# A change to a kernel

A Trainium2 kernel in Tile. Each change is traced through the code before it is run; then its result is given, and at the end why.

## The inputs

From the reference program:

~~~python
D_MODEL = 1024
BATCH = 1
SEQ = 512
DEPTH = 1
GRID_W = 64
CTX_LEN = 256
RMS_EPS = 1e-6
SSD_HEAD_DIM = 64
SSD_WIDTH = D_MODEL
SSD_HEADS = SSD_WIDTH // SSD_HEAD_DIM
SSD_GROUPS = 2
SSD_STATE = 128
SSD_CONV = 3
SSD_CHUNK = 128
SSD_XBC = SSD_WIDTH + 2 * SSD_GROUPS * SSD_STATE
POOL_WINDOWS = (2, 4, 8, 16)
POOL_WIDTH = D_MODEL // 2
POOL_GROUP_DIM = POOL_WIDTH // len(POOL_WINDOWS)
NA_HEAD_DIM = 64
NA_WIDTH = D_MODEL // 2
NA_HEADS = NA_WIDTH // NA_HEAD_DIM
NA_KH = 8
NA_KW = 16
MIX_WIDTH = SSD_WIDTH + POOL_WIDTH + NA_WIDTH
IN_WIDTH = SSD_WIDTH + SSD_XBC + 2 * SSD_HEADS + POOL_WIDTH + 3 * NA_WIDTH
PEER_HEADS = 8
PEER_NKEYS = 128
PEER_EXPERTS = PEER_NKEYS * PEER_NKEYS
PEER_QDIM = 256
PEER_TOPK = 16
PEER_BLOCK = 128
kernel_name = 'hybrid_ssd_pool_natten_peer_dit'
_drawn_inputs = setup_inputs
def setup_inputs(seed: int = 0) -> dict:
    key = jax.random.key(seed)
    ks = jax.random.split(key, 24)
    L, D = DEPTH, D_MODEL
    nrm = lambda k, shape, s: jax.random.normal(k, shape, jnp.float32) * s
    dt0 = jnp.exp(jax.random.uniform(ks[9], (L, 2, SSD_HEADS), jnp.float32, math.log(1e-3), math.log(1e-1)))
    dt_bias = dt0 + jnp.log(-jnp.expm1(-dt0))
    return {
        'x': nrm(ks[0], (BATCH, SEQ, D), 1.0),
        'c': nrm(ks[1], (BATCH, D), 1.0),
        'ctx': nrm(ks[2], (BATCH, CTX_LEN, D), 1.0),
        'c_ctx': nrm(ks[3], (D,), 0.5),
        'ada_w': nrm(ks[4], (L, D, 6 * D), 0.5 * D ** -0.5),
        'ada_b': nrm(ks[5], (L, 6 * D), 0.01),
        'norm1_g': 1.0 + nrm(ks[6], (L, D), 0.01),
        'w_in': nrm(ks[7], (L, D, IN_WIDTH), D ** -0.5),
        'conv_w': nrm(ks[8], (L, SSD_CONV, SSD_XBC), SSD_CONV ** -0.5),
        'conv_b': nrm(ks[10], (L, SSD_XBC), 0.01),
        'a_log': jnp.log(jax.random.uniform(ks[11], (L, 2, SSD_HEADS), jnp.float32, 1.0, 16.0)),
        'dt_bias': dt_bias,
        'd_skip': 1.0 + nrm(ks[12], (L, SSD_HEADS), 0.1),
        'ssd_norm_g': 1.0 + nrm(ks[13], (L, SSD_WIDTH), 0.01),
        'pool_w': nrm(ks[14], (L, len(POOL_WINDOWS), POOL_GROUP_DIM, POOL_GROUP_DIM), POOL_GROUP_DIM ** -0.5),
        'pool_scale': 1.0 + nrm(ks[15], (L, POOL_WIDTH), 0.1),
        'na_rpb': nrm(ks[16], (L, NA_HEADS, 2 * NA_KH - 1, 2 * NA_KW - 1), 0.02),
        'w_out': nrm(ks[17], (L, MIX_WIDTH, D), MIX_WIDTH ** -0.5),
        'norm2_g': 1.0 + nrm(ks[18], (L, D), 0.01),
        'peer_wq': nrm(ks[19], (L, D, PEER_HEADS * PEER_QDIM), D ** -0.5),
        'peer_keys': nrm(ks[20], (L, PEER_HEADS, 2, PEER_NKEYS, PEER_QDIM // 2), (PEER_QDIM // 2) ** -0.5),
        'peer_u': nrm(ks[21], (L, PEER_EXPERTS, D), D ** -0.5),
        'peer_v': nrm(ks[22], (L, PEER_EXPERTS, D), PEER_TOPK ** -0.5),
        'final_g': 1.0 + nrm(ks[23], (D,), 0.01),
    }
def setup_inputs(seed=0):
    import zlib
    import numpy as np
    out = dict(_drawn_inputs(seed))
    spreads = {}
    factors = {'ctx': 3.932,
     'c_ctx': 3.865,
     'ada_b': 5.026,
     'norm1_g': 8.0,
     'conv_b': 64.0,
     'd_skip': 47.216,
     'ssd_norm_g': 64.0,
     'pool_scale': 3.921,
     'na_rpb': 64.0,
     'norm2_g': 64.0,
     'final_g': 34.655}
    for name, (base, spread) in spreads.items():
        noise = np.random.default_rng([zlib.crc32(name.encode()), seed]).standard_normal(out[name].shape)
        drawn = base * np.exp(spread * noise) if base else spread * noise
        out[name] = __import__('jax').numpy.asarray(drawn.astype(out[name].dtype))
    for name, factor in factors.items():
        out[name] = (out[name] * factor).astype(out[name].dtype)
    return out
~~~

## The kernel

This version passes the check below. Parts that the changes do not touch are left out, as marked.

~~~python
import numpy as np
from contextlib import ExitStack
import concourse.bass as bass
import concourse.tile as tile
from concourse import mybir
F32 = mybir.dt.float32
F32R = mybir.dt.float32r
F16 = mybir.dt.float16
I32 = mybir.dt.int32
U32 = mybir.dt.uint32
AF = mybir.ActivationFunctionType
ALU = mybir.AluOpType
AX = mybir.AxisListType
PSUM = bass.MemoryType.PSUM
P = 128
D = 1024
KB = D // P
SEQ = 512
CTX = 256
NTOK = SEQ + CTX
NX = SEQ // P
# ... lines 22 to 28 left out
TD = 384
TQ = 32
NQ = TD // TQ
# ... lines 32 to 126 left out
def build(tc, A, out, dbg=None):
    nc = tc.nc
    V, S, G, PE = nc.vector, nc.scalar, nc.gpsimd, nc.tensor
# ... lines 130 to 136 left out
        def sb(self, name, bufs=1, side="left"):
            with tc.using_default_side(side):
                return self.st.enter_context(tc.tile_pool(name=name, bufs=bufs))
        def ps(self, name, bufs=1, side="left"):
# ... lines 141 to 144 left out
    def split(hi, lo, full, eng=None, lows=None):
        S.activation(hi, full, AF.Copy)
# ... lines 147 to 193 left out
    epsc = pers.tile([P, 1], F32, name="epsc")
    V.memset(epsc, EPS)
# ... lines 196 to 205 left out
    gd_d = tc.dram_tile([NQ, P, P, TQ], F32, name="gd_d")
    act_d = tc.dram_tile([len(AHEAD), P, TD], F32, name="act_d")
    mod_d = tc.dram_tile([2, 4, 512], F32, name="mod_d")
    def rstd_of(pool, ssq, n, width):
        std = pool.tile([P, n], F32, name="std")
        S.activation(std, ssq, AF.Sqrt, bias=epsc, scale=1.0 / width)
        r = pool.tile([P, n], F32, name="rstd")
        V.reciprocal(r, std)
        return r
    wsp = Pools()
    ws = Stream()
    ws.extend(wsp, "G", 3, 2, "left")
# ... lines 218 to 253 left out
    for t in range(NT):
        src = A["x"][t * P:(t + 1) * P, :] if t < NX else A["ctx"][(t - NX) * P:(t - NX + 1) * P, :]
# ... lines 256 to 258 left out
    S.activation(a1.tile([P, 1], F32, name="warm"), epsc, AF.Sqrt)
    ssq = a1.tile([P, NT], F32, name="ssq")
    def x_norm(t):
        S.activation(xT[:, :, t * P:(t + 1) * P], xin[t].rearrange("p (k c) -> p k c", k=KB), AF.Square, accum_out=ssq[:, t:t + 1])
        r = rstd_of(a1, ssq[:, t:t + 1], 1, D)
        V.tensor_scalar(xin[t], xin[t], r, None, ALU.mult)
    def x_T(t):
        for q4 in range(2):
# ... lines 267 to 273 left out
            else:
                S.activation(dst, pt, AF.Copy)
    slots = [xsn[:, t, :] for t in range(NT)] + [ap.rearrange("p a b -> p (a b)")[:, 0:1024] for ap in (Bn, BT, CT)]
# ... lines 277 to 301 left out
    def a_mod(q):
# ... lines 303 to 308 left out
        ks = slice(2 * q, 2 * q + 2)
        mt = mod1T[:, ks]
        bias = colv[:, 76:92].rearrange("p (k s) -> p k s", s=2)[:, ks].unsqueeze(3).broadcast_to([P, 2, 2, 2])
        V.tensor_tensor(mt, pv[:, 1], bias, ALU.add)
# ... lines 313 to 315 left out
    def u_high(kb):
        uf = a1.tile([P, NTOK], F32, name="uf", bufs=2)
        for cond, cs in ((0, slice(0, SEQ)), (1, slice(SEQ, NTOK))):
            V.tensor_scalar(uf[:, cs], xT[:, kb, cs], sc1T[:, kb, cond:cond + 1], mod1T[:, kb, 0, cond:cond + 1], ALU.mult, ALU.add)
        ulow[kb] = []
        split(uh[:, kb, :], ul[:, kb, :], uf[:, :SEQ], G, ulow[kb])
# ... lines 322 to 376 left out
    def projC(c0):
        accs = [psG.tile([P, 512], F32, name="acc") for _ in range(NT - NX)]
# ... lines 379 to 388 left out
    def ada_bank(bank, pool):
# ... lines 390 to 392 left out
        for k in range(KB):
            n = (bank - 1) * KB + k
            for jj in range(2):
# ... lines 396 to 398 left out
                if jj == 0 and bank == 1:
                    S.activation(w if k else dst, w, AF.Copy, scale=ck)
                    if k:
                        G.tensor_tensor(dst, dst, w, ALU.add)
# ... lines 403 to 439 left out
    def dt_part():
# ... lines 441 to 454 left out
        S.activation(dts[:, :SEQ], pds[0], AF.Copy)
        S.activation(dts[:, SEQ:], pds[1], AF.Copy)
# ... lines 457 to 466 left out
        S.activation(t1, t1, AF.Exp, scale=-1.0)
        V.tensor_scalar(t2, t1, 2.0, None, ALU.add)
        V.reciprocal(t2, t2)
# ... lines 470 to 482 left out
    for cb in range(12):
# ... lines 484 to 487 left out
        S.activation(xp[:, 1:513], px, AF.Copy)
        n = SEQ
        if cb < 10:
            S.activation(xp[:, 515:771], pc[:, :CTX], AF.Copy)
# ... lines 492 to 511 left out
        S.activation(dst[:, 4:6, :], pt[:, 0:2, :], AF.Copy)
# ... lines 513 to 523 left out
    def pool_out(b, src, dst):
        pp = psG.tile([P, 512], F32, name="acc")
        PE.matmul(pp, pw[:, b, :], src[:, 8:520], start=True, stop=True)
        S.activation(dst[:, 8:520], pp, AF.Copy, scale=pscale[:, b:b + 1])
        nc.scalar.dma_start(mix_d[8 + b], dst[:, 8:520])
    for b in range(4):
# ... lines 530 to 534 left out
        G.memset(pl[:, 0:8], 0.0)
        G.memset(pl[:, 520:528], 0.0)
        S.activation(pl[:, 8:520], px, AF.Copy)
        a, bb = pl2.tile([P, LP], F32, name="pa"), pl2.tile([P, LP], F32, name="pb")
        G.tensor_tensor(a[:, 1:528], pl[:, 0:527], pl[:, 1:528], ALU.add)
        cur, nxt = a, bb
        for w in WINDOWS[1:b + 1]:
            d, lo = w // 4, w // 2
            G.tensor_tensor(nxt[:, lo:LP - lo], cur[:, lo - d:LP - lo - d], cur[:, lo + d:LP - lo + d], ALU.add)
            cur, nxt = nxt, cur
        G.tensor_tensor(nxt[:, 8:520], cur[:, 8:520], pcnt, ALU.mult)
        G.tensor_tensor(nxt[:, 8:520], nxt[:, 8:520], pl[:, 8:520], ALU.subtract)
# ... lines 547 to 549 left out
    for b in range(4):
        px, pc = projT(A["w_in"][:, K0 + b * P:K0 + (b + 1) * P])
        S.activation(kT[:, b, :SEQ], px, AF.Copy)
        S.activation(kT[:, b, SEQ:], pc[:, :CTX], AF.Copy, scale=-1.0)
# ... lines 554 to 592 left out
    def z_out(part, t):
        zt = m2.tile([P, 512], F32, name="ztl")
        S.activation(zt, zacc.pop(t), AF.Copy)
# ... lines 596 to 604 left out
    def q_out(b):
        S.activation(qT[:, b, :].rearrange("p (g r c) -> p r g c", g=4, c=16),
                     zacc.pop(b).rearrange("p (r g c) -> p r g c", g=4, c=16), AF.Copy, scale=HD ** -0.5)
# ... lines 608 to 657 left out
    def half_of(g):
        return slice(g * 512, (g + 1) * 512), slice(g * 8, (g + 1) * 8)
    SB = m1.tile([P, 4, D], F32, name="SB")
    st, tmp = {}, {}
    def st_in(i, c, w, g):
        gs, hs = half_of(g)
        tmp[i, g] = m2.tile([P, 512], F32, name="xd", bufs=1)
        V.tensor_tensor(hv(tmp[i, g]), hv(xsn[:, c, gs]), hbc(w[:, c, hs]), ALU.mult)
    def st_mm(i, prev, c, to, nxt, g):
        gs, hs = half_of(g)
# ... lines 668 to 671 left out
        if prev is not None:
            V.tensor_tensor(hv(st[nxt][:, gs]), hv(st[prev][:, gs]), hbc(to[:, c, hs]), ALU.mult)
        tmp[i, g] = ps
    def st_add(i, prev, nxt, g):
        gs, hs = half_of(g)
        ps = tmp.pop((i, g))
        if prev is None:
            S.activation(st[nxt][:, gs], ps, AF.Copy)
# ... lines 680 to 691 left out
    def c_mm(c):
        ct = slice(c * P, (c + 1) * P)
# ... lines 694 to 702 left out
    def u_in(c, u):
        g, hs = u // 2, slice(u * 4, u * 4 + 4)
        ms = []
        for d, msk in enumerate((U_in, L_in)):
            ms.append(m2.tile([P, 4, P], F32, name=f"ms{d}"))
            V.tensor_tensor(ms[d], mb(msk), hb(an[:, d, c, hs]), ALU.mult)
        t1 = m2.tile([P, 4, P], F32, name="t1", bufs=3)
        t2 = m2.tile([P, 4, P], F32, name="t2")
        for d, (t, tri) in enumerate(((t1, "U"), (t2, "L"))):
            for j in range(4):
                S.activation(t[:, j, :], cbm[g, tri], AF.Copy, scale=dtn[:, d, c, u * 4 + j:u * 4 + j + 1])
# ... lines 714 to 737 left out
    def y_init(c):
        ys[c] = m2.tile([P, D], F32, name="y") if c < 2 else xsn[:, c + 2, :]
        G.tensor_tensor(hv(ys[c]), hv(xsn[:, c, :]), hbc(rowv[:, 64:80]), ALU.mult)
    def o_mm(c, g, d):
        gs, hs = half_of(g)
        offp[c, g, d] = psM.tile([P, 512], F32, name="mm")
        PE.matmul(offp[c, g, d], CT[:, g, c * P:(c + 1) * P], st[d, c][:, gs], start=True, stop=True)
    def o_add(c, g, d):
        gs, hs = half_of(g)
        yt = m2.tile([P, 512], F32, name="ytmp")
        V.tensor_tensor(hv(yt), hv(offp.pop((c, g, d))), hbc((inF if d == "f" else inB)[:, c, hs]), ALU.mult)
        G.tensor_tensor(ys[c][:, gs], ys[c][:, gs], yt, ALU.add)
    def y_add(c, g):
        gs, hs = half_of(g)
# ... lines 752 to 756 left out
            zts[c, g] = m2.tile([P, 4, P], F32, name=nm, **({"bufs": 3} if nm == "t1" else {})).rearrange("p a b -> p (a b)")
# ... lines 758 to 761 left out
    def f_gate(c):
        if "yraw" in dbg:
            nc.sync.dma_start(dbg["yraw"][c * P:(c + 1) * P, :], ys[c])
        for g in range(2):
            gs, hs = half_of(g)
            G.tensor_tensor(ys[c][:, gs], ys[c][:, gs], zts[c, g], ALU.mult)
    def f_square(c):
        fin[c] = m2.tile([P, 2], F32, name="ysq")
        for g in range(2):
            gs, hs = half_of(g)
            S.activation(zts.pop((c, g)), ys[c][:, gs], AF.Square, accum_out=fin[c][:, g:g + 1])
    def f_norm(c):
        sq = fin[c]
        V.tensor_tensor(sq[:, 0:1], sq[:, 0:1], sq[:, 1:2], ALU.add)
        rs = rstd_of(m2, sq[:, 0:1], 1, D)
        V.tensor_scalar(ys[c], ys[c], rs, None, ALU.mult)
# ... lines 778 to 783 left out
    def f_out(c, q4):
        ft = ys[c][:, q4 * 512:(q4 + 1) * 512].rearrange("p (a b) -> p a b", a=4)
        b4 = slice(q4 * 4, q4 * 4 + 4)
# ... lines 787 to 804 left out
    for c in range(4):
# ... lines 806 to 817 left out
        at(f0 + 2, f_norm, c)
# ... lines 819 to 839 left out
    def i_high(i):
# ... lines 841 to 844 left out
        elif kind == "p":
            ks = slice(2 * n - 8, 2 * n - 6)
            split(mix["h"][:, ks, :].rearrange("p k t -> p (k t)"), mix["l"][:, ks, :].rearrange("p k t -> p (k t)"), raw, G if n == 4 else None, ilows)
        else:
            ts_ = slice(n * P, (n + 1) * P)
# ... lines 850 to 854 left out
    warm = m1.tile([P, 1], F32, name="warm")
# ... lines 856 to 861 left out
    at(57, S.activation, warm, epsc, AF.Exp)
# ... lines 863 to 881 left out
    def a_scores(m):
        hp, g, _ = units[2 * m]
        sps = [psS.tile([P, 512], F32, name="sps") for _ in range(2)]
        for lat in (True, False):
            for hh in range(2):
                hr = slice(64 * hh, 64 * hh + 64)
                ks = (kT[hr, hp, :SEQ].rearrange("p (r c) -> p r c", c=64)[:, :, KCOL[g]:KCOL[g] + 32] if lat
                      else kT[hr, hp, SEQ:])
                PE.matmul(sps[hh][:, 0:256] if lat else sps[hh][:, 256:512], qT[hr, hp, g * P:(g + 1) * P], ks,
# ... lines 891 to 899 left out
    def a_exp(n):
# ... lines 901 to 903 left out
        S.activation(pr, sps, AF.Exp, scale=-1.0, bias=mn[:, 1:2], accum_out=sm[:, 0:1])
        au[n] = (pr, sm)
    def a_norm(n):
        pr, sm = au[n]
        V.reciprocal(sm[:, 1:2], sm[:, 0:1])
        (G if n % 2 else V).tensor_scalar(pr, pr, sm[:, 1:2], None, ALU.mult)
# ... lines 910 to 916 left out
    def a_copy(n):
        pT = nat.tile([P, 4, P], F32, name="pT")
        S.activation(pT, au[n], AF.Copy)
# ... lines 920 to 968 left out
    h = o1.tile([P, NX, D], F32, name="h")
# ... lines 970 to 998 left out
    def o_first(low):
        for t in range(NX):
            ts_ = slice(t * P, (t + 1) * P)
# ... lines 1002 to 1013 left out
    for j, kk in enumerate((5, 0, 1, 2, 3)):
        for t in range(NX):
            at(O0 + 6 + (4 * j + t) * 61 // 19, o_part, kk, t)
    for t in range(NX):
# ... lines 1018 to 1045 left out
    ssq = o2.tile([P, NX, 2], F32, name="ssq2")
# ... lines 1047 to 1050 left out
    def out_end(t, half, acc):
        hs = slice(half * 512, (half + 1) * 512)
        tmp = o2.tile([P, 512], F32, name="otmp", bufs=2)
        V.tensor_tensor(tmp, acc, g1r[:, hs], ALU.mult)
        (G if half == 0 else V).tensor_tensor(h[:, t, hs], h[:, t, hs], tmp, ALU.add)
        S.activation(tmp, h[:, t, hs], AF.Square, accum_out=ssq[:, t, half:half + 1])
    for kk in (6, 7):
        w = out_w(kk, 0)
        for t in range(NX):
# ... lines 1060 to 1062 left out
    accs = [psO.tile([P, 512], F32, name="acc") for _ in range(NX)]
    for i, kk in enumerate((4, 5, 0, 1, 2)):
        w = out_w(kk, 1)
        if i == 2:
            row_bc(bcr, 2, 0, nc.scalar)
            row_bc(bcr2, 1, 2, nc.scalar)
            G.tensor_tensor(bcr, bcr, n2row, ALU.mult)
            G.tensor_tensor(bcr, bcr, n2row, ALU.add)
        for t in range(NX):
# ... lines 1072 to 1079 left out
    S.activation(o2.tile([P, 1], F32, name="warm"), epsc, AF.Sqrt)
# ... lines 1081 to 1087 left out
    def h_add(t):
        G.tensor_tensor(h[:, t, 512:], h[:, t, 512:], xns[t][:, 0:512], ALU.add)
    def h_square(t):
        S.activation(xns[t][:, 0:512], h[:, t, 512:], AF.Square, accum_out=ssq[:, t, 1:2])
    def norm2(t):
        V.tensor_tensor(ssq[:, t, 0:1], ssq[:, t, 0:1], ssq[:, t, 1:2], ALU.add)
        r = rstd_of(o2, ssq[:, t, 0:1], 1, D)
        V.tensor_scalar(xns[t], h[:, t, :], r, None, ALU.mult)
        nc.scalar.dma_start(h_d[t * P:(t + 1) * P, :], h[:, t, :])
    def norm2_T(t):
# ... lines 1098 to 1102 left out
        if t == 3:
            G.tensor_tensor(u2G, xn, bcr, ALU.mult)
    def norm2_scale(t):
        for q4 in range(2):
            ufs[q4] = o2.tile([P, 4, P], F32, name=f"uf{q4}")
            for j in range(4):
# ... lines 1109 to 1111 left out
                else:
                    S.activation(ufs[q4][:, j, :], pts[q4][:, j, :], AF.Identity, scale=sc2T[:, kb:kb + 1], bias=sh2T[:, kb:kb + 1])
    def norm2_split(t, q4):
        ks, ts_ = slice(q4 * 4, q4 * 4 + 4), slice(t * P, (t + 1) * P)
        split(u2h[:, ks, ts_], u2l[:, ks, ts_], ufs[q4], V if q4 or t else G)
# ... lines 1117 to 1121 left out
    wqs[0] = wspl(wq[0], KB, G)
# ... lines 1123 to 1128 left out
    for t in range(NX):
# ... lines 1130 to 1146 left out
    early, late = slice(0, 256), slice(256, 512)
# ... lines 1148 to 1150 left out
    e_split(AHEAD[0], 0, G)
# ... lines 1152 to 1186 left out
    u_depth, u_eng = [0], [G]
# ... lines 1188 to 1194 left out
    G.tensor_tensor(u2G, u2G, bcr2, ALU.add)
# ... lines 1196 to 1201 left out
    for m in range(2):
        S.activation(qk01[m], pqs[m], AF.Copy)
# ... lines 1204 to 1223 left out
    for cd in cds:
        G.memset(cd, NEG)
    vv_ = [tk.tile([P, 8, 2, 16], F32, name=f"v{t}") for t in range(NX)]
    ix_ = [tk.tile([P, 8, 2, 16], U32, name=f"ix{t}") for t in range(NX)]
# ... lines 1228 to 1236 left out
    ts_a = [tk.tile([P, 8, 16], F32, name=f"ts{t}") for t in range(NX)]
    pos_a = [tk.tile([P, 8, 16], U32, name=f"pos{t}") for t in range(NX)]
    def scores(hi, pq):
        if hi < 2:
            keys, qk = keys01[hi], qk01[hi]
        else:
# ... lines 1243 to 1245 left out
            S.activation(qk, pq, AF.Copy)
        ps = psO.tile([P, 512], F32, name="acc")
        for t in range(NX):
            PE.matmul(ps[:, t * P:(t + 1) * P], qk[:, t * P:(t + 1) * P], keys, start=True, stop=True)
        sc = sc1.tile([P, NX, P], F32, name="sc", bufs=4)
        S.activation(sc, ps.rearrange("p (t k) -> p t k", t=NX), AF.Copy)
# ... lines 1252 to 1254 left out
        for t in range(NX):
# ... lines 1256 to 1259 left out
    def top_pairs(t, h0, nh):
        hs = slice(h0, h0 + nh)
        cd = cds[t % 2][:, hs]
        v1, v2 = vv_[t][:, hs, 0, :], vv_[t][:, hs, 1, :]
# ... lines 1264 to 1282 left out
    for hi in range(16):
# ... lines 1284 to 1287 left out
        if 0 < hi < 15:
            wqs[hi + 1] = wspl(wq[hi + 1], KB, G if hi > 1 else V)
# ... lines 1290 to 1298 left out
        if hi == 2:
            G.iota(iota16, pattern=[[1, 16], [0, P]], base=0, channel_multiplier=0, allow_small_or_imprecise_dtypes=True)
            G.iota(iotaA, pattern=[[1, P], [0, 2]], base=0, channel_multiplier=0, allow_small_or_imprecise_dtypes=True)
# ... lines 1302 to 1318 left out
    slots = {}
    def route(t):
        ix, ts, pos = ix_[t], ts_a[t], pos_a[t]
        g = tk2.tile([P, 16, 8], F32, name="g")
        e = tk2.tile([P, 8, 16], F32, name="e")
        V.tensor_tensor(e, ts, ts[:, :, 0:1].broadcast_to([P, 8, 16]), ALU.subtract)
# ... lines 1325 to 1357 left out
        V.reciprocal(es, es)
# ... lines 1359 to 1363 left out
        slots[t] = (res[0], res[1], g)
# ... lines 1365 to 1369 left out
    def g_load(k):
        if k < P:
            rows[k] = gt.tile([P, 2 * D], F32, name="row")
            G.indirect_dma_start(out=rows[k], out_offset=None, in_=A["peer_uv"],
# ... lines 1374 to 1377 left out
    def g_act(k):
        S.activation(actG[:, k:k + 1], actG[:, k:k + 1], AF.Gelu)
        S.activation(wG[:, k:k + 1], actG[:, k:k + 1], AF.Copy, scale=gG[:, k:k + 1])
# ... lines 1381 to 1386 left out
    def slots_T(t):
# ... lines 1388 to 1390 left out
        qs = slice(t * 16, (t + 1) * 16)
        def by8(j):
            return pt[:, j, :].rearrange("p (q k) -> p q k", k=8)
        S.activation(ixT[:, qs, 1, :], by8(0), AF.Copy)
        S.activation(ixT[:, qs, 0, :], by8(1), AF.Copy)
        S.activation(gwT[:, qs, 0, :], by8(2), AF.Copy, scale=GSCALE)
# ... lines 1397 to 1409 left out
    def weights_T(n):
        if n % 4 == 0:
            gq[0] = sg.tile([P, P, TQ], F32, name="stg")
# ... lines 1413 to 1416 left out
        for q4 in range(2):
# ... lines 1418 to 1423 left out
            S.activation(stg[:, :, t0:t0 + 4].rearrange("p a t -> p t a"), ps, AF.Copy, scale=1.0 / GSCALE)
# ... lines 1425 to 1452 left out
            slots_T(0)
        if t == 2:
            slots_T(1)
    go_ahead(1)
    slots_T(2)
    rtp.close()
    tkp.close()
    sgp = Pools()
    sg = sgp.sb("sg", bufs=2, side="right")
    gdp = Pools()
    gs2 = gdp.sb("gd2", bufs=2, side="right")
    psD = gdp.ps("psD", bufs=4)
    hot(0)
    go_ahead(1)
    for n in range(TD // 8):
        weights_T(n)
    g_acc(NMID - 1)
    g_load(NMID + 3)
    whole(ahead)
    gdp.close()
    psp.close()
    ep = Pools()
    esp = Pools()
    ex = esp.sb("ex", bufs=2)
    glp = Pools()
    gl = glp.sb("gl", bufs=4)
    gls = [gl]
    psV = ep.ps("psV", bufs=1)
    accT = [[psV.tile([P, 512], F32, name=f"pv{t}{hf}") for hf in range(2)] for t in range(3)]
    ac, ww, sqs, fss = {}, {}, {}, {}
    def e_load(a, i):
        if i == 0 and a in AHEAD:
            ac[a] = gl.tile([P, TD], F32, name="acl")
            nc.sync.dma_start(ac[a], act_d[AHEAD.index(a)])
        elif (a, i) not in ld:
            e_fetch(a, i)
    def e_high(a, i):
        if (a, i) in ld and (a, i) not in sp:
            lows[a, i] = []
            e_split(a, i, None, lows[a, i])
    def e_low(a, i):
        for f in lows.pop((a, i), ()):
            f()
    lows = {}
    gds = {}
    def e_weights(a):
        if a % 8 == 4 or a == 0:
            m = 8 if 0 < a < P - 4 else 4
            n = NQ if a else NQ - 1
            if m == 4:
                gd = gls[0].tile([P, NQ, 4 * TQ], F32, name="gd4", bufs=1)
            else:
                gd = gls[1].tile([P, NQ, 8 * TQ], F32, name="gd", bufs=2)
            nc.sync.dma_start(gd[:, 0:n, :], gd_d[0:n, :, a:a + m, :].rearrange("q b a t -> b q (a t)"))
            if n < NQ:
                G.tensor_copy(gd[:, n, :], gq[0][:, 0:4, :].rearrange("p a t -> p (a t)"))
            for j in range(m):
                gds[a + j] = gd[:, :, j * TQ:(j + 1) * TQ]
    def e_u(a):
        if a in AHEAD:
            return
        pu = u_block(*sp[a, 0])
        ac[a] = ex.tile([P, TD], F32, name="act")
        S.activation(ac[a], pu[:, :TD], AF.Gelu)
    def e_w(a):
        x = ac.pop(a)
        xq = x.rearrange("p (q t) -> p q t", q=NQ)
        V.tensor_tensor(xq, xq, gds.pop(a), ALU.mult)
        wh = ex.tile([P, TD], F32R, name="wwh", bufs=3)
        wl = ex.tile([P, TD], F32R, name="wwl", bufs=3)
        lows[a, 2] = []
        split(wh, wl, x, None, lows[a, 2])
        ww[a] = (wh, wl)
    def e_v(a, t, hfs=(0, 1)):
        wh, wl = ww[a]
        vh, vl = sp[a, 1]
        for hf in hfs:
            mm3(accT[t][hf], wh[:, t * P:(t + 1) * P], wl[:, t * P:(t + 1) * P], vh[:, hf, :], vl[:, hf, :],
                a == 0, a == P - 1)
    def f_load():
        nc.sync.dma_start(fgr, A["rowg"][:, D:2 * D])
        row_bc(g2r, 2, 2, nc.sync)
    hx = {}
    def h_load():
        hr = gls[1].tile([P, NQ, 8 * TQ], F32, name="gd", bufs=2).rearrange("p q t -> p (q t)")
        for t in (3, 0, 1, 2):
            hx[t] = u2G if t == 3 else hr[:, t * D:(t + 1) * D]
            nc.sync.dma_start(hx[t], h_d[t * P:(t + 1) * P, :])
    def f_mul(t, hf):
        if hf == 0:
            sqs[t] = gt.tile([P, 2 * D], F32, name="row")
            fss[t] = e1.tile([P, 2], F32, name="fss", bufs=2)
        sq = sqs[t]
        hs = slice(hf * 512, (hf + 1) * 512)
        src = accT[t][hf] if t < 3 else accG[:, hs]
        if "peer" in dbg:
# ... lines 1549 to 1576 stand in the diff
    LAST = 3
    done = [sum(1 if a + 2 in AHEAD else 2 for a in range(i)) for i in range(P + 1)]
    kG = [NMID + min(P - NMID, -(-done[i] * (P - NMID) // done[P - 8])) for i in range(P + 1)]
    with order:
        e_weights(0)
        sgp.close()
        gls.append(glp.sb("gl2"))
        e1 = ep.sb("e1", side="right")
        g2r = e1.tile([P, D], F32, name="g2r")
        fgr = e1.tile([P, D], F32, name="fgr")
        for i in range(-6, P + 1):
            within(lambda a: e_load(a, 0), i + 6)
            within(lambda a: e_load(a, 1), i + 4)
            if i > -5:
                within(e_weights, i + 6)
            now = range(kG[i], kG[i + 1]) if 0 <= i < P else ()
            within(e_w, i + 1)
            for k in now:
                g_dot(k)
            within(lambda a: e_high(a, 0), i + 3)
            within(lambda a: e_high(a, 1), i + 1)
            within(lambda a: e_low(a, 2), i + 1)
            within(lambda a: e_low(a, 0), i + 3)
            within(lambda a: e_low(a, 1), i + 1)
            for k in now:
                g_act(k)
            within(e_u, i + 2)
            for k in now:
                g_acc(k)
                g_load(k + 4)
            if 0 <= i < P - LAST:
                for t in range(3):
                    e_v(i, t)
# ... lines 1610 to 1653 stand in the diff
    wp.close()
    wop.close()
    wxp.close()
    rp.close()
    wsp.close()
    root.close()
def kernel(**inputs):
    import concourse.bacc as _bacc
    from concourse.bass_utils import run_bass_kernel_spmd as _run
    arrays = layout(inputs)
    nc = _bacc.Bacc("TRN2", target_bir_lowering=False, num_devices=1)
    A = {n: nc.dram_tensor("in_" + n, SHAPES[n], F32, kind="ExternalInput").ap() for n in SHAPES}
    out = nc.dram_tensor("out_0", (SEQ, D), F32, kind="ExternalOutput").ap()
    with tile.TileContext(nc) as tc:
        build(tc, A, out)
    r = _run(nc, [{"in_" + n: arrays[n] for n in SHAPES}], core_ids=[0])
    return r.results[0]["out_0"].reshape(1, SEQ, D)
~~~

## The check

Each version is built for the chip and then run in the instruction-level simulator with its race detector on. The run must end, and the outputs must be finite and agree with the reference within bounds. A version can fail by a data race, a semaphore race, a deadlock, NaN or inf, wrong values, a read of memory that it has not written, or a refusal by the build. The simulator fills memory that was never written with NaN and refuses most reads of bytes that still belong to an earlier tile. Tile gives a tile its slot at its first write; tiles of one tag take their slots in the order in which the code first writes them, while other ready work may be reordered; a deadlock over slots is found when the kernel is built. The race detector takes semaphore waits and drains, with what follows from them, as order. Queue order serves between TensorE's matmuls and transposes, except in the row-tile case below; on another engine it does not order a compute instruction's write after an earlier compute instruction's read, whatever the distance. It also counts as data races, when nothing orders them, two engines on one PSUM bank and 32-partition quadrant, reads included; two matmuls from different row tiles of one tiling mode into one bank and quadrant; and two Pool instructions in which different Q7 cores both read or both write the same 16 partitions, the cores being counted from each operand's start partition. A wait on an engine's compute instruction covers its earlier compute instructions. Most reads of SBUF or PSUM bytes last written under another tensor's name are refused, padding included.

## Change 1, to the kernel above

~~~diff
--- before.py
+++ after.py
@@ -1549,28 +1549,19 @@
             V.tensor_copy(sq[:, hs], src)
             nc.sync.dma_start(dbg["peer"][t * P:(t + 1) * P, hs], sq[:, hs])
         V.tensor_tensor(sq[:, hs], src, g2r[:, hs], ALU.mult)
-        (V if t == 2 else G).tensor_tensor(hx[t][:, hs], sq[:, hs], hx[t][:, hs], ALU.add)
+        V.tensor_tensor(hx[t][:, hs], sq[:, hs], hx[t][:, hs], ALU.add)
     def f_sq(t, hf):
         hs = slice(hf * 512, (hf + 1) * 512)
         S.activation(sqs[t][:, hs], hx[t][:, hs], AF.Square, accum_out=fss[t][:, hf:hf + 1])
     def f_rstd(t):
         V.tensor_tensor(fss[t][:, 0:1], fss[t][:, 0:1], fss[t][:, 1:2], ALU.add)
         return rstd_of(e1, fss[t][:, 0:1], 1, D)
-    def f_gain(t, hf):
-        hs = slice(hf * 512, (hf + 1) * 512)
-        (V if t == 2 else G).tensor_tensor(sqs[t][:, D + hf * 512:D + hf * 512 + 512], hx[t][:, hs], fgr[:, hs], ALU.mult)
-    def f_norm(t):
-        r = f_rstd(t)
+    def f_norm(t, r):
         y = sqs[t][:, D:2 * D]
-        if t in (1, 2):
-            S.activation(y[:, 0:512], y[:, 0:512], AF.Copy, scale=r)
-            V.tensor_scalar(y[:, 512:], y[:, 512:], r, None, ALU.mult)
-            for hf in range(2):
-                hs = slice(hf * 512, (hf + 1) * 512)
-                nc.sync.dma_start(out[t * P:(t + 1) * P, hs], y[:, hs])
-        else:
-            S.activation(y, y, AF.Copy, scale=r)
-            nc.sync.dma_start(out[t * P:(t + 1) * P, :], y)
+        for hf in range(2):
+            hs = slice(hf * 512, (hf + 1) * 512)
+            V.scalar_tensor_tensor(y[:, hs], hx[t][:, hs], r, fgr[:, hs], ALU.mult, ALU.mult)
+            (nc.sync, nc.scalar)[hf].dma_start(out[t * P:(t + 1) * P, hs], y[:, hs])
     def within(f, i):
         if 0 <= i < P:
             f(i)
@@ -1610,44 +1601,37 @@
                 del ww[i]
             if i == 64:
                 f_load()
-            if i == P - 6:
+            if i == P - 12:
                 h_load()
-            if i == P - 4:
+            if i == P - 8:
                 f_mul(3, 0)
                 f_mul(3, 1)
-            if i == P - 3:
+            if i == P - 7:
                 f_sq(3, 0)
                 f_sq(3, 1)
-                f_gain(3, 0)
-                f_gain(3, 1)
             if i == P - 1:
-                S.activation(e1.tile([P, 1], F32, name="warm"), epsc, AF.Sqrt)
+                r3 = f_rstd(3)
         for a, t in ((3, 0), (2, 0), (3, 1), (1, 0), (2, 1), (1, 1)):
             e_v(P - a, t)
             if a == 1:
                 f_mul(t, 0)
+                f_sq(t, 0)
                 f_mul(t, 1)
-                f_gain(t, 0)
-                f_gain(t, 1)
+                f_sq(t, 1)
                 if t:
-                    f_sq(0, 0)
-                    f_sq(0, 1)
+                    r0 = f_rstd(0)
                 else:
-                    f_norm(3)
+                    f_norm(3, r3)
         for hf in range(2):
             for a in range(P - 3, P):
                 e_v(a, 2, (hf,))
-        f_mul(2, 0)
-        f_sq(2, 0)
-        f_norm(0)
-        f_sq(1, 0)
-        f_mul(2, 1)
-        f_gain(2, 0)
-        f_sq(2, 1)
-        f_gain(2, 1)
-        f_sq(1, 1)
-        f_norm(2)
-        f_norm(1)
+            f_mul(2, hf)
+            f_sq(2, hf)
+        r1_ = f_rstd(1)
+        f_norm(0, r0)
+        r2 = f_rstd(2)
+        f_norm(2, r2)
+        f_norm(1, r1_)
     glp.close()
     esp.close()
     ep.close()
~~~

### Trace

**1. The diff, hunk by hunk.**
- `f_mul`: the add into `hx[t][:, hs]` moves from GpSimd to VectorE for all t.
- `f_gain` is removed. `f_norm(t, r)` takes `r` as an argument, and one `V.scalar_tensor_tensor` per half writes `y = sqs[t][:, D:2*D]`. The stores go out on `nc.sync` (hf 0) and `nc.scalar` (hf 1).
- `h_load` moves from i = 122 to i = 116. It touches tag `gd` (pool `gl2`, bufs 2) and `u2G`.
- `f_mul(3, ·)` moves from i = 124 to i = 120. It touches `accG`, tag `row` and tag `fss` (bufs 2). `f_sq(3, ·)` moves from 125 to 121.
- At i = 127 the `warm` Sqrt becomes `r3 = f_rstd(3)`, with tags `std` and `rstd` in pool `e1`.
- The tail is reordered: `r0`, `r1_` and `r2` are computed apart from their `f_norm`.

**2. `f_mul` and `f_norm` operands.** The add reads `sq` and `hx`, both SBUF tiles from partition 0, so the two inputs start in the same quadrant. `scalar_tensor_tensor` reads `hx`, the [P,1] scalar `r` and `fgr`, all SBUF from partition 0, and computes (hx·r)·fgr. The old code computed (hx·fgr)·r, which differs only in rounding. `y` is written before its DMA reads it. `f_sq` writes `sqs[t][:, 0:D]`, which is disjoint from `y`. The two stores name disjoint columns of `out`, and ScalarE is a legal HWDGE issuer. These hunks are sound.

**3. Does `h_load` at i = 116 find a `gd` slot?** `e_weights(i + 6)` allocates for `a % 8 == 4` with `m = 8 if 0 < a < P - 4`.
- a = 108 is allocated at i = 102 and read by `e_w(108..115)` at i = 107..114.
- a = 116 is allocated at i = 110 and read at i = 115..122.
- a = 124 has m = 4 and uses tag `gd4`.

At the end of i = 116 the tile of a = 108 has had its last reader, at i = 114. `hr` takes that slot while a = 116 holds the other. `hr` has 12 × 256 = 3072 = 3·D columns, which is enough for t = 0, 1, 2. Two live tiles fit two slots.

**4. Does `h_load` overwrite `u2G` too early, and is `accG` complete at i = 120?** `kG` reaches P when `done[i] >= done[P - 8]`, so `kG[120] = 128`, and `now` is empty from i = 120.
- The last `g_acc(k)` is therefore traced at i ≤ 119, before `f_mul(3, 0)` reads `accG` at i = 120. That read is safe.
- `g_dot(k)` still runs for `range(kG[117], kG[120])` at i = 117..119, after the load `hx[3] = u2G` at i = 116.
- `AHEAD` and `NMID` are left out. With `done` rising by up to 2 per trip, `kG[117] < 128` when (done[120] − done[117])·(P − NMID) ≥ done[120].

The body of `g_dot` is left out, so whether it reads `u2G` cannot be shown. If it does, the late dots take `h` in place of the normalised input, which gives finite wrong values at run time. This stays open as a secondary concern.

**5. `fss` slots (bufs 2).** The first writes come in the order fss3 (i = 121), fss0, fss1, fss2, each by `f_sq`.
- fss3 is last read by the Sqrt in `f_rstd(3)` at i = 127.
- fss1 is first written by `f_sq(1, 0)` and needs fss3's slot, which the Sqrt at i = 127 has already freed.
- fss2 is first written by `f_sq(2, 0)` and needs fss0's slot. That slot is freed by the Sqrt in `r0 = f_rstd(0)`, which is traced earlier.

The Sqrt writes `std`, so this chain depends on step 6.

**6. `std` and `rstd` slots.** `e1 = ep.sb("e1", side="right")` takes the default `bufs=1`. `rstd_of` allocates `pool.tile([P, n], F32, name="std")` and `pool.tile([P, n], F32, name="rstd")` with no `bufs`, so each tag has one slot. In the passing code `f_norm` called `f_rstd` and consumed `r` at once, so only one `rstd` was ever live. The new order is as follows.
- i = 127: `r3` is written.
- Pair (1, 0): `f_norm(3, r3)` reads r3 twice, which releases it.
- Pair (1, 1): `r0 = f_rstd(0)` writes r0 into the free slot.
- After the hf loop: `r1_ = f_rstd(1)`. Its Sqrt writes std1, and the slot is free because r0's reciprocal read std0. Its `V.reciprocal(r, std)` needs the `rstd` slot, which r0 holds until `f_norm(0, r0)`, traced one line later. `f_norm(0, r0)` does not depend on r1_, so the scheduler can run that ready work first. r1_ then gets the slot. This overlap can be resolved.
- `r2 = f_rstd(2)`: the Sqrt needs `std`, which r1_'s reciprocal has freed. The reciprocal needs `rstd`, which r1_ holds until `f_norm(1, r1_)`, the last line. `f_norm(2, r2)` waits on r2.

Is this a cycle? `f_norm(1, r1_)` reads `hx[1]`, `r1_` and `fgr`, and writes `sqs[1][:, D:]`. None of these depends on r2 or `f_norm(2)`. First writes stay in code order r3, r0, r1_, r2, and the ready `f_norm(1)` may be moved ahead of r2's reciprocal. The sequence r0, norm0, r1_, norm1, r2, norm2 satisfies every dependency.

**7. `with order:`.** The whole block is traced under `with order:`, and its definition is left out. If it pins VectorE to trace order, the reciprocal of r1_ precedes the reads of r0 in `f_norm(0)` on the same queue. That forms a slot cycle. The passing tail gives a test of this. Its allocation order was fss3, fss0, fss1, fss2 and its first writes were fss3, fss0, fss2, fss1. `f_sq(2, 0)` followed `f_norm(3)`, and `f_sq(1, 0)` stood after `f_norm(0)`, ahead of which `f_sq(2, 0)` was placed. Each first write was thus traced only after the slot's last reader, and every `f_rstd` sat next to its consumer. That placement is what a pinned order requires. It is consistent with a pinned order but does not prove one. Under it, `r1_ = f_rstd(1)` before `f_norm(0, r0)` cannot be scheduled with one `rstd` slot, and r2 before `f_norm(1, r1_)` repeats the fault.

**8. `row` slots and PSUM.** `sqs[3]` takes a `row` slot at i = 120, after the last `g_load` and `g_acc`. The bufs of `gt` are left out. As before, sqs0, sqs1 and sqs2 are live together, and sqs3 is released after `f_norm(3)`. `f_mul(2, 0)` reads `accT[2][0]` while TensorE writes `accT[2][1]`, which is a separate tile and bank. `f_mul(t, ·)` follows `e_v(127, t)`, the stop matmul. Removing the warm Sqrt removes no wait that data needs.

**9. Weighing.** The printed lines show two `rstd` tiles overlapping in trace order on a one-slot tag, twice, with the writer and the blocking readers all on VectorE inside an ordering context. A slot deadlock is found at build, so it comes before any run-time fault. If the scheduler is free to reorder there, the early `u2G` overwrite of step 4 is the next risk and would give wrong values. The forecast is a deadlock over the `rstd` slot.

Verdict before the run: it deadlocks (chance of passing: 17 in 100).

### Result

The version deadlocked.

~~~text
DeadlockException: Deadlock detected!
Tile rstd_17107 (needed by I-17108, InstReciprocal from kernel.py::213) is waiting for a slot of tag 'rstd' (without tag= or offset=, a tile's tag is its name) of pool 'e1' (bufs=1); all of that tag's slots are held by rstd_17076.
If the tiles on a line above must be live at the same time, raise bufs= for their tag or give some of them another tag.
  line 1651, in kernel: with tile.TileContext(nc) as tc:
~~~

## Trying a fix

Steps 6 and 7 found it: rstd_17107, written by reciprocal I-17108, is likely r1_, and rstd_17076 is likely r0, still awaiting f_norm(0, r0). Two slots are needed. Step 4's likely early u2G overwrite is mended by loading after trip 119.

~~~diff
--- before.py
+++ after.py
@@ -207,8 +207,8 @@
     act_d = tc.dram_tile([len(AHEAD), P, TD], F32, name="act_d")
     mod_d = tc.dram_tile([2, 4, 512], F32, name="mod_d")
-    def rstd_of(pool, ssq, n, width):
+    def rstd_of(pool, ssq, n, width, **kw):
         std = pool.tile([P, n], F32, name="std")
         S.activation(std, ssq, AF.Sqrt, bias=epsc, scale=1.0 / width)
-        r = pool.tile([P, n], F32, name="rstd")
+        r = pool.tile([P, n], F32, name="rstd", **kw)
         V.reciprocal(r, std)
         return r
@@ -1556,5 +1556,5 @@
     def f_rstd(t):
         V.tensor_tensor(fss[t][:, 0:1], fss[t][:, 0:1], fss[t][:, 1:2], ALU.add)
-        return rstd_of(e1, fss[t][:, 0:1], 1, D)
+        return rstd_of(e1, fss[t][:, 0:1], 1, D, bufs=2)
     def f_norm(t, r):
         y = sqs[t][:, D:2 * D]
@@ -1602,5 +1602,5 @@
             if i == 64:
                 f_load()
-            if i == P - 12:
+            if i == P - 9:
                 h_load()
             if i == P - 8:
~~~

At most two rstd tiles overlap: r0 with r1_, then r1_ with r2, whose slot f_norm(0, r0) frees beforehand. The extra one-column slot replaces the removed warm tile of e1. At the end of trip 119 every g_dot has been traced, and the gd tile of block 108 is free. The remaining risks are the left-out ordering context and the unprinted row slot count, both of which fit the previous tail. Chance of passing: 86 in 100.

The patched version passed the check.

The pass confirms that a second `rstd` slot removes the deadlock, so the patch cures the fault; it was not run on a chip. The later `h_load` was not tested alone, and its hazard is a guess at the left-out `g_dot`, `AHEAD` and `NMID`. It gives up three trips of the earlier load. Tracing `r1_` after `f_norm(0, r0)` and `r2` after `f_norm(1, r1_)` should also mend the slots, but no such version was run.

## Why change 1 failed

The rule comes from the message: tiles of one tag that must be live together need more `bufs` or another tag. Before the change, `f_norm` began with `r = f_rstd(t)`, so every reader of one result was traced before the next `V.reciprocal(r, std)`. The default `bufs=1` of `e1` was enough for that. The change traces `r1_ = f_rstd(1)` before `f_norm(0, r0)`, the only reader of `r0`, so two `rstd` tiles are live in trace order on that one slot. The readers were likely held behind the reciprocal by `with order:`, whose definition is left out.

On a chip. The build stops while the instructions are being ordered, so no program exists and nothing reaches a chip.

The trace in hindsight. Steps 6 and 7 decided it. Step 6 is false in "This overlap can be resolved": the build found no order and stopped on tag `rstd`. Step 7 reversed that on a guess about the left-out `order`, and the result fits the guess. Step 6's like claim, that `f_norm(1)` may be moved ahead of r2's reciprocal, rests on the same free reordering, and the result gives it no support. Step 1 is inexact in "moves from GpSimd to VectorE for all t": the old line `(V if t == 2 else G)` already ran the add for t = 2 on VectorE. Steps 4 and 8 rested on left-out lines (`g_dot`, `AHEAD`, `NMID`, the bufs of `gt`). The second concern, `u2G` loaded at i = 116, never reached a run. The patched version loads at the end of i = 119, after the last `g_dot` is traced, so it does not have that overlap and its pass does not show whether the concern was real.

To carry over. When a change moves a helper's call away from the reader of its result, count how many tiles of the helper's tag are then live in trace order and compare with that tag's `bufs`, the pool default included. Do not count on reordering to free the slot when writer and readers share an engine inside an ordering block.
